# A change to a kernel

A Trainium2 kernel in Tile. Each change is traced through the code before it is run; then its result is given, and at the end why.

## The inputs

From the reference program:

~~~python
D_MODEL = 1024
BATCH = 1
SEQ = 512
DEPTH = 2
N_MIXERS = 2
HEAD_DIM = 64
ROPE_THETA = 10000.0
NORM_EPS = 1e-6
NSA_HEADS = 16
NSA_KV_HEADS = 4
CMP_LEN = 32
CMP_STRIDE = 16
CMP_HIDDEN = 256
SLC_LEN = 64
SLC_TOPK = 16
WIN_LEN = 512
FORCE_BONUS = 1e4
SLC_Q_CHUNK = 16
NSA_IN_DIM = NSA_HEADS * HEAD_DIM + 6 * NSA_KV_HEADS * HEAD_DIM + 3 * NSA_HEADS
SWA_HEADS = 16
SWA_KV_HEADS = 2
SWA_WINDOW = 128
SWA_IN_DIM = SWA_HEADS * HEAD_DIM + 2 * SWA_KV_HEADS * HEAD_DIM
Q_BLOCK = 128
D_FF = 2816
CONV_WIDTH = 3
N_A = (DEPTH + 1) // 2
N_B = DEPTH // 2
N_MIXERS_2 = 4
ROPE_THETA_2 = 500000.0
LN_EPS = 1e-5
RMS_EPS = 1e-6
MAX_POS_OFFSET = 4096
DIFF_HEADS = 8
DIFF_HEAD_DIM = 64
FOX_HEADS = 16
FOX_HEAD_DIM = 64
MLA_HEADS = 16
MLA_NOPE = 64
MLA_ROPE = 32
MLA_V = 64
MLA_Q_RANK = 384
MLA_KV_RANK = 256
MOBA_HEADS = 16
MOBA_HEAD_DIM = 64
MOBA_BLOCK = 256
MOBA_TOPK = 3
MOBA_Q_CHUNK = 32
PARTIAL_ROT = 64 // 4
DEEPNORM_ALPHA = (2 * DEPTH) ** 0.25
def setup_inputs(seed=0):
    out = dict(first_inputs(seed))
    for name, value in second_inputs(seed + 1).items():
        if name != "x":
            out[name + "_2"] = value
    return out
def setup_inputs(seed=0):
    import zlib
    import numpy as np
    out = dict(_drawn_inputs(seed))
    spreads = {}
    factors = {'nsa_cmp_pe': 5.905,
     'nsa_gate_b': 3.392,
     'swa_sinks': 2.851,
     'ffn_conv_b': 3.724,
     'norm_mix': 5.32,
     'norm_final': 2.709,
     'diff_lambda_q1_2': 200.0,
     'diff_lambda_q2_2': 8.0,
     'diff_lambda_k2_2': 8.0,
     'diff_subln_g_2': 117.378,
     'ffn_conv_b_2': 8.0,
     'swa_b_o': 8.0,
     'diff_lambda_k1_2': 8.0}
    for name, (base, spread) in spreads.items():
        noise = np.random.default_rng([zlib.crc32(name.encode()), seed]).standard_normal(out[name].shape)
        drawn = base * np.exp(spread * noise) if base else spread * noise
        out[name] = __import__('jax').numpy.asarray(drawn.astype(out[name].dtype))
    for name, factor in factors.items():
        out[name] = (out[name] * factor).astype(out[name].dtype)
    return out
~~~

## The kernel

This version passes the check below. Parts that the changes do not touch are left out, as marked.

~~~python
# ... lines 1 to 3 stand in the diff
import concourse.tile as tile
from concourse import mybir
F32 = mybir.dt.float32
F32R = mybir.dt.float32r
I32 = mybir.dt.int32
AF = mybir.ActivationFunctionType
OP = mybir.AluOpType
AX = mybir.AxisListType
PSUM = bass.MemoryType.PSUM
P = 128
T = 512
D = 1024
KD = 8
NF = 22
BIG = -1.0e30
ALPHA = math.sqrt(2.0)
# ... lines 20 to 25 stand in the diff
    want, live = [None, None], [True, True]
    while live[0] or live[1]:
        ok = [live[i] and (want[i] is None or want[i] in marks) for i in range(2)]
        assert ok[0] or ok[1], want
        if ok[0] and ok[1]:
            i = 0 if done[0] / total[0] <= done[1] / total[1] else 1
# ... lines 32 to 34 left out
        try:
            v = next(gens[i])
# ... lines 37 to 47 left out
    for _ in gen:
# ... lines 49 to 56 left out
    for _, w, u, k in sorted(events):
# ... lines 58 to 78 left out
NCOLS = _n
class Weights:
    def __init__(self, nc, pool, rb, hb):
        self.nc, self.pool, self.rb, self.hb = nc, pool, rb, hb
        self.plan = []
        self.raw, self.split = {}, {}
        self.nl = self.ns = self.nu = 0
    def add(self, ap, pool=False):
        self.plan.append((ap, pool))
    def load(self):
        ap, _ = self.plan[self.nl]
        n = ap.shape[-1]
        t = self.pool.tile([P, 1024], F32, name="wraw", tag="wraw", bufs=self.rb)
        self.nc.sync.dma_start(t[:, :n], ap)
        self.raw[self.nl] = (t, n)
        self.nl += 1
    def _split(self):
        t, n = self.raw.pop(self.ns)
        hi = self.pool.tile([P, 1024], F32R, name="whi", tag="whi", bufs=self.hb)
        lo = self.pool.tile([P, 1024], F32R, name="wlo", tag="wlo", bufs=self.hb)
        self.nc.scalar.copy(hi[:, :n], t[:, :n])
        eng = self.nc.gpsimd if self.plan[self.ns][1] else self.nc.vector
        eng.tensor_tensor(out=lo[:, :n], in0=t[:, :n], in1=hi[:, :n].bitcast(F32), op=OP.subtract)
        self.split[self.ns] = (hi, lo)
# ... lines 103 to 105 left out
    def next(self):
        while self.nl < min(self.rb, len(self.plan)) :
            self.load()
        while self.ns < min(self.nu + self.hb, len(self.plan)):
            self._split()
        r = self.split.pop(self.nu)
# ... lines 112 to 121 stand in the diff
        self.W = Weights(nc, self.wp, 3, 3)
        self.plan()
        c = self.const
        self.x = c.tile([P, KD, T], F32, name="x")
        self.cols = c.tile([P, NCOLS], F32, name="cols")
        self.ident = c.tile([P, P], F32, name="ident")
        self.tri = c.tile([P, T], F32, name="tri")
        self.ones = c.tile([P, 4], F32, name="ones")
        nc.scalar.dma_start(self.cols, I["cols"])
        self.W.load()
        for k in range(KD):
            (nc.sync if k % 2 else nc.scalar).dma_start(self.x[:, k, :], I["xT"][k])
        self.W.load()
        nc.gpsimd.dma_start(self.ident, I["ident"])
        nc.gpsimd.dma_start(self.tri, I["tri"])
# ... lines 137 to 145 stand in the diff
        o = COLS[name] + i
        return self.cols[:, o:o + n]
    def eps(self, e):
        return self.col({1e-6: "eps6", 1e-5: "eps5"}[e])
    def proj(self, ps, h, M=P):
        yield from self.proj_w(ps, h, self.W.next(), M, slice(0, T))
    def proj_w(self, ps, h, w, M, sl):
# ... lines 153 to 161 stand in the diff
        for sl in HALVES:
            for (ps, M), w in zip(todo, ws):
                _run(self.proj_w(ps, h, w, M, sl))
    def split_h(self, h, k, src, g=None):
        nc = self.nc
        hh, hl = h
        if g is None:
            nc.scalar.copy(hh[:, k], src)
            nc.vector.tensor_tensor(out=hl[:, k], in0=src, in1=hh[:, k].bitcast(F32), op=OP.subtract)
        else:
            nc.scalar.activation(hh[:, k], src, AF.Copy, scale=g)
            nc.vector.scalar_tensor_tensor(hl[:, k], src, g, hh[:, k].bitcast(F32), op0=OP.mult, op1=OP.subtract)
    def new_h(self):
        return (self.hp.tile([P, KD, T], F32R, name="hh", tag="hh", bufs=1),
                self.hp.tile([P, KD, T], F32R, name="hl", tag="hl", bufs=1))
    def acc_sq(self, acc, src, first):
        nc = self.nc
        if first:
            nc.scalar.activation(acc, src, AF.Square)
        else:
            s = self.hp.tile([P, T], F32, name="sq", tag="sq", bufs=2)
# ... lines 183 to 190 stand in the diff
        u = self.sm.tile([P, n], F32, name="u" + tag, tag="u" + tag, bufs=2)
# ... lines 192 to 195 left out
        for _ in range(3):
# ... lines 197 to 199 left out
            a = r
# ... lines 201 to 208 stand in the diff
        self.col_sum(acc, ones, tag, ps)
# ... lines 210 to 212 left out
    def rstd_rep(self, acc, eps=1e-6):
        r = self.rstd_of(acc, self.ones[:, 0:2], eps, "t", "n")
        ps = self.replicate(r, "t")
# ... lines 216 to 218 left out
    def softmax_tile(self, ps, W, mask, init, pt, nm, sm):
        nc = self.nc
        nc.vector.tensor_tensor_reduce(out=pt, in0=ps, in1=mask, scale=-0.125, scalar=init,
                                       op0=OP.add, op1=OP.min, accum_out=nm)
        nc.scalar.activation(pt, pt, AF.Exp, bias=nm, scale=-1.0, accum_out=sm)
    def causal_steps(self, qs, slot, kh, kl, st, norm, mask=None, scale=None):
        nc = self.nc
        pt = self.ap.tile([P, 1280], F32, name="pt", tag="pt", bufs=self.npt)
# ... lines 227 to 229 left out
        st["pt"] = pt
        def tiles(ts):
# ... lines 232 to 243 stand in the diff
                    src = ps[:, o:o + W]
                    o += W
                    dst = pt[:, OFF[t]:OFF[t] + W]
                    c = slice(t, t + 1)
                    if mask is None:
                        nc.vector.tensor_tensor_reduce(out=dst, in0=src, in1=self.tri[:, 384 - t * P:512], scale=-0.125,
                                                       scalar=3.0e38, op0=OP.add, op1=OP.min, accum_out=nm[:, c])
                    else:
                        mask(src, t, W, dst, nm[:, c])
                    nc.scalar.activation(dst, dst, AF.Exp, bias=nm[:, c], scale=-1.0, accum_out=sm[:, c])
                cs = slice(ts[-1], ts[0] + 1)
                nc.vector.reciprocal(rc[:, cs], sm[:, cs])
                if scale is not None:
                    nc.vector.tensor_scalar(rc[:, cs], rc[:, cs], scale, None, op0=OP.mult)
                for t in ts:
                    norm(t, pt[:, OFF[t]:OFF[t] + (t + 1) * P], rc[:, t:t + 1])
                return sum(2 * (t + 1) * 54 for t in ts)
            return f
        return [tiles([3]), tiles([2]), tiles([1, 0])]
    def transpose_steps(self, st):
        nc = self.nc
        st["T"] = {}
        def grp(js):
            def f():
# ... lines 268 to 279 stand in the diff
                nc.scalar.copy(hi[:, :w], bank[:, :w])
                nc.vector.tensor_tensor(out=lo[:, :w], in0=bank[:, :w], in1=hi[:, :w].bitcast(F32), op=OP.subtract)
                for j in js:
                    st["T"][j] = (hi, lo, st["T"][j][2])
                return n * 110
            return f
        return [grp([0]), grp([1, 3]), grp([2])]
    def pv_steps(self, st, o, vs, first, last):
        def grp(js, f0, l0):
            def f():
                c = 0
                for j in js:
                    hi, lo, off = st["T"][j]
# ... lines 293 to 301 left out
    def qstack(self, src, psum=False):
        nc = self.nc
        eng = nc.vector if psum else nc.gpsimd
        qs = self.ap.tile([P, 2, T], F32R, name="qs", tag="qs", bufs=self.nqs)
        nc.scalar.copy(qs[0:64, 0], src[0:64])
        nc.scalar.copy(qs[64:128, 1], src[64:128])
        eng.tensor_tensor(out=qs[64:128, 0], in0=src[0:64], in1=qs[0:64, 0].bitcast(F32), op=OP.subtract)
        eng.tensor_tensor(out=qs[0:64, 1], in0=src[64:128], in1=qs[64:128, 1].bitcast(F32), op=OP.subtract)
# ... lines 310 to 315 left out
            kh = self.kv.tile([P, T], F32R, name="kh", tag=self.ktag, bufs=self.nk)
            kl = self.kv.tile([P, T], F32R, name="kl", tag=self.ktag, bufs=self.nk)
# ... lines 318 to 323 left out
    def rope(self, ps, C, S, mask, bias=None):
# ... lines 325 to 339 left out
    def rope_sum(self, ps, C, S, mask, bias=None):
# ... lines 341 to 343 left out
    def plan(self):
        I, W = self.I, self.W
# ... lines 346 to 391 left out
    def prep(self, k, gain):
        xk = self.x[:, k]
        self.split_h(self.h, k, xk, self.col(gain, k))
# ... lines 395 to 398 left out
    def out_first(self, parts, need, each):
        yield ("need", need)
        for m in range(8):
            ps = self.bank("mm")
# ... lines 403 to 426 stand in the diff
    def o_split(self, o):
        nc = self.nc
        oh = self.kv.tile([P, T], F32R, name="oh", tag=self.ktag, bufs=self.nk)
        ol = self.kv.tile([P, T], F32R, name="ol", tag=self.ktag, bufs=self.nk)
        nc.scalar.copy(oh, o)
        nc.vector.tensor_tensor(out=ol, in0=o, in1=oh.bitcast(F32), op=OP.subtract)
        return oh, ol
    def o_merge(self, bank, dst):
# ... lines 435 to 438 left out
    def nsa(self):
        nc, I = self.nc, self.I
        with ExitStack() as st:
            self.kv = st.enter_context(self.tc.tile_pool(name="nsa_kv", bufs=1))
# ... lines 443 to 450 left out
            KC = kv.tile([P, 2, 4, 32], F32R, name="KC")
# ... lines 452 to 458 left out
                self.ap = ap = pre.enter_context(self.tc.tile_pool(name="nsa_hd", bufs=1))
                self.npt, self.nqs = 3, 2
                cm = ap.tile([P, 4, 2, 32], F32R, name="cm")
# ... lines 462 to 485 left out
        def each(m, ps, sl=None):
# ... lines 487 to 489 left out
    def _nsa_pre(self, ap, C, S, VT, gates, KC, VC, mask, K):
        nc, I = self.nc, self.I
# ... lines 492 to 500 left out
        for i in (0, 4, 5, 6, 7):
# ... lines 502 to 509 left out
            else:
                if i < 6:
                    m, s = self.rope(ps, C, S, mask)
                for a in range(2):
                    for par in range(2):
                        src = slice(a * 64, a * 64 + 64)
                        dst = slice(par * 64, par * 64 + 64)
                        if i < 6:
                            nc.vector.tensor_tensor(out=Ek[dst, 2 * (i - 4) + a], in0=m[src, par::2],
                                                    in1=s[src, par::2], op=OP.add)
                        else:
                            nc.vector.tensor_tensor(out=Ev[dst, 2 * (i - 6) + a], in0=ps[src, par::2],
                                                    in1=rep[src, par::2], op=OP.mult)
        banks = [self.bank("mm"), self.bank("mm"), self.bank("o"), self.bank("o")]
        hh, hl = self.h
        for c in range(4):
            wh, wl = self.W.next()
            for j in range(4):
                t = slice(j * P, (j + 1) * P)
# ... lines 529 to 537 stand in the diff
            nc.vector.scalar_tensor_tensor(VT[:, j, :, 64:128], src, r[:, j:j + 1], VT[:, j, :, 0:64].bitcast(F32),
                                           op0=OP.mult, op1=OP.subtract)
        ps = self.bank("mm")
        _run(self.proj(ps, self.h, M=48))
        z = ap.tile([P, T], F32, name="z", tag="rw", bufs=1)[:48]
        nc.vector.tensor_tensor(out=z, in0=ps[:48], in1=rep[:48], op=OP.mult)
        nc.vector.tensor_scalar(z, z, self.col("gateb")[:48], -87.0, op0=OP.add, op1=OP.max)
        nc.scalar.activation(z, z, AF.Exp, scale=-1.0)
        pst = self.bank("t")
        for t in range(4):
            nc.tensor.transpose(pst[:, t * 48:(t + 1) * 48], z[:, t * P:(t + 1) * P], self.ident[:48, :48])
# ... lines 549 to 552 left out
        for n, E in enumerate((Ek, Ev)):
            dst = psh[:124, n * 256:(n + 1) * 256]
            for half in range(2):
# ... lines 556 to 560 left out
                pb = pe.rearrange("p (l a b) -> p l a b", a=1, b=1).to_broadcast([P, 8, 4, 31])
# ... lines 562 to 564 left out
                Bh2 = Bh.rearrange("p l g c -> p l (g c)")
                Bl2 = Bl.rearrange("p l g c -> p l (g c)")
                for c in range(2):
                    wh, wl = self.W.next()
                    for i in range(4):
# ... lines 570 to 578 stand in the diff
        nc.scalar.copy(hx, psh[:124])
        nc.vector.tensor_scalar(hu, hu, 0.044715, 1.0, op0=OP.mult, op1=OP.add)
        nc.vector.tensor_tensor(out=hu, in0=hu, in1=hx, op=OP.mult)
        nc.scalar.activation(hu, hu, AF.Tanh, scale=math.sqrt(2.0 / math.pi))
# ... lines 583 to 585 left out
        for i in range(4):
            nc.tensor.transpose(pst[:, i * 124:(i + 1) * 124], hx[:, i * P:(i + 1) * P], self.ident[:124, :124])
# ... lines 588 to 591 left out
        src = pst[:, :496].rearrange("p (a b) -> p a b", b=124)
# ... lines 593 to 599 left out
        src = psk[:64, :124].rearrange("p (a b) -> p a b", b=31)
# ... lines 601 to 608 left out
        src = psv[:32, :256].rearrange("p (a b) -> p a b", b=64)
# ... lines 610 to 612 left out
    def _nsa_heads(self, ap, K, VT, gates, KC, VC, cm, idr, qs, parts):
# ... lines 614 to 616 left out
        def cmp_scores(p):
            def f():
                g = p // 2
                bank = self.bank("s")
# ... lines 621 to 630 stand in the diff
                nc.vector.tensor_reduce(out=mx, in_=pf, op=OP.max, axis=AX.X)
                nc.vector.tensor_scalar(mx, mx, -1.0e20, None, op0=OP.max)
                cf = pc.rearrange("p t h c -> p (t h) c")
                mb = mx.rearrange("p (a b) -> p a b", b=1).to_broadcast([P, 8, 32])
                nc.vector.tensor_tensor(out=cf, in0=pf, in1=mb, op=OP.subtract)
                nc.scalar.activation(cf, cf, AF.Exp, scale=0.125)
# ... lines 637 to 640 left out
                nc.vector.reciprocal(s2, s2)
                nc.vector.tensor_tensor(out=sc, in0=sc, in1=gates[:, :, 6 * p:6 * p + 6:3], op=OP.mult)
                fb = s2.rearrange("p (a b) -> p a b", b=1).to_broadcast([P, 8, 32])
                nc.gpsimd.tensor_tensor(out=cf, in0=cf, in1=fb, op=OP.mult)
                info["pc", p] = pc
                return 1200
            return f
        def cmp_transpose(p):
# ... lines 649 to 656 stand in the diff
                nc.vector.tensor_tensor(out=lo, in0=bank[:64], in1=hi.bitcast(F32), op=OP.subtract)
                info["pt", p] = (hi, lo)
                return 440
            return f
        def qk(u, go):
            i, b = u // 2, u % 2
            p, a, g = i // 2, i % 2, i // 4
            first = a == 0 and b == 0
            if not go:
                return 4 if first else 3
            st = info[u] = {}
# ... lines 668 to 671 left out
        def tpv(u, go):
            i, b = u // 2, u % 2
            p, a, g = i // 2, i % 2, i // 4
            first = a == 0 and b == 0
# ... lines 676 to 704 left out
    def ffn(self, i, rms, each):
        nc = self.nc
        with ExitStack() as st:
            fp = st.enter_context(self.tc.tile_pool(name=f"ffn{i}", bufs=1))
            gh = fp.tile([P, NF, T], F32R, name="gh")
            gl = fp.tile([P, NF, T], F32R, name="gl")
# ... lines 711 to 713 left out
            for f in range(NF):
# ... lines 715 to 717 left out
                else:
                    _run(self.proj(pa, self.h))
                    if f == 0:
                        _, rep = self.rstd_rep(self.acc)
# ... lines 722 to 732 left out
                nc.scalar.activation(th, y, AF.Tanh, scale=0.5)
# ... lines 734 to 739 left out
                    nc.vector.scalar_tensor_tensor(u, pu, 0.5, y, op0=OP.mult, op1=OP.mult)
# ... lines 741 to 752 stand in the diff
                            ws.append(self.W.next())
# ... lines 754 to 762 stand in the diff
        nc, I = self.nc, self.I
        with ExitStack() as st:
            self.kv = kv = st.enter_context(self.tc.tile_pool(name="swa_kv", bufs=1))
# ... lines 766 to 808 left out
            def first(m, ps):
# ... lines 810 to 813 left out
            def qk(i, go):
# ... lines 815 to 818 left out
                def tiles(ts):
                    def f():
                        if not box:
                            box["pt"] = ap.tile([P, 896], F32, name="pt", tag="pt", bufs=3)
                            box["nm"] = self.sm.tile([P, 4], F32, name="nm", tag="nm", bufs=6)
                            box["sm"] = self.sm.tile([P, 4], F32, name="sm", tag="sm", bufs=6)
# ... lines 825 to 830 stand in the diff
                            q = qs[p][:, a, t * P:(t + 1) * P]
                            src[t] = ps[:, (t % 2) * 256:][:, :W]
# ... lines 833 to 838 stand in the diff
                            d = box["pt"][:, WO[t]:WO[t] + W]
                            self.softmax_tile(src[t], W, wm[:, 256 - W:], nsk[:, i:i + 1], d,
                                              box["nm"][:, t:t + 1], box["sm"][:, t:t + 1])
                        sl = slice(ts[0], ts[-1] + 1)
                        e = e[:, sl]
                        nc.scalar.activation(e, box["nm"][:, sl], AF.Exp, bias=sk[:, i:i + 1])
                        nc.vector.tensor_tensor(out=e, in0=e, in1=box["sm"][:, sl], op=OP.add)
                        nc.vector.reciprocal(e, e)
                        for n, t in enumerate(ts):
                            W = 256 if t else 128
# ... lines 849 to 853 left out
            def tpv(i, go):
# ... lines 855 to 858 left out
                def trans(js):
                    def f():
# ... lines 861 to 863 left out
                        lo = ap.tile([P, T], F32R, name="ptl", tag="ptl", bufs=3)
                        for j in js:
                            box[j] = (hi, lo, n * P)
# ... lines 867 to 875 stand in the diff
                        return n * 110
                    return f
                def pv(js, first):
                    def f():
                        if first:
                            box["o"] = self.bank("o")
                        for j in js:
                            hi, lo, off = box[j]
                            w = 256 if j < 3 else 128
                            for n, part in enumerate((hi, lo)):
# ... lines 886 to 889 left out
                def end():
# ... lines 891 to 906 left out
        self.nc.vector.scalar_tensor_tensor(xm, xm, ALPHA, ps, op0=OP.mult, op1=OP.add)
    def ln_rest(self, i, whole, last=False):
        nc = self.nc
        def each(m, ps, sl=slice(0, T)):
# ... lines 911 to 932 left out
    def layer_norm(self, i, sl, x7, sq7, last):
        nc = self.nc
        ps = self.bank("t")
        ones = self.ones[:, 0:2]
# ... lines 937 to 951 left out
        for c, col in enumerate((r, mu)):
# ... lines 953 to 956 left out
        if not last:
            hh, hl = self.h
        for k in range(KD):
# ... lines 960 to 969 left out
            else:
                nc.vector.tensor_tensor(out=hl[:, k, sl], in0=xk, in1=hh[:, k, sl].bitcast(F32), op=OP.subtract)
    def values_tok(self, evac):
        hh, hl = self.h
        for half in range(2):
            banks = [self.bank("mm"), self.bank("mm"), self.bank("o"), self.bank("o")]
            for c in range(4):
                wh, wl = self.W.next()
                for j in range(4):
                    t = slice(j * P, (j + 1) * P)
# ... lines 980 to 988 stand in the diff
                evac(half, j, banks[j])
    def diff(self):
        nc, I = self.nc, self.I
        with ExitStack() as st:
            self.kv = kv = st.enter_context(self.tc.tile_pool(name="diff_kv", bufs=1))
# ... lines 994 to 999 left out
            with self.tc.tile_pool(name="diff_pre", bufs=1) as pp:
# ... lines 1001 to 1029 left out
            VH, VL = [], []
# ... lines 1031 to 1105 left out
                    of = ap.tile([P, T], F32, name="of", tag="of", bufs=1)
                    nc.vector.scalar_tensor_tensor(of, o(), g08, rr, op0=OP.mult, op1=OP.mult)
                    oh = kv.tile([P, T], F32R, name="oh", tag="vt", bufs=16)
                    ol = kv.tile([P, T], F32R, name="ol", tag="vt", bufs=16)
# ... lines 1110 to 1122 left out
    def fox(self):
        nc, I = self.nc, self.I
        with ExitStack() as st:
            self.kv = kv = st.enter_context(self.tc.tile_pool(name="fox_kv", bufs=1))
# ... lines 1127 to 1200 left out
            def tpv(i, go):
# ... lines 1202 to 1209 left out
                def end():
# ... lines 1211 to 1213 left out
                    if a == 1:
                        oh = kv.tile([P, T], F32R, name="oh", tag="vt", bufs=16)
                        ol = kv.tile([P, T], F32R, name="ol", tag="vt", bufs=16)
# ... lines 1217 to 1222 left out
                return [t[0], t[1], v[0], t[2], v[1], v[2], end]
            def heads():
                return _pipeline(16, qk, tpv, self.lag, lambda i: f"q{i // 2}" if i % 2 == 0 else None,
                                 lambda i: f"pair{i // 2}" if i % 2 else None,
                                 lambda i: f"o{i // 2}" if i % 2 else None)
            _merge(heads(), 16 * 3300.0, gen_b(), 15 * 5184.0 + KA * 8 * 648.0, 3.0 * 3300.0)
            self.new_stage()
            self.out_rest(parts, self.ln_rest(2, False), True)
    def dump(self, i):
        if self.dbg is not None:
# ... lines 1233 to 1238 stand in the diff
        for k in range(KD):
# ... lines 1240 to 1242 left out
        if upto < 2:
# ... lines 1244 to 1246 left out
        if upto < 3:
# ... lines 1248 to 1263 left out
        self.ffn(3, False, self.ln_rest(3, True, last=True))
# ... lines 1265 to 1284 left out
    idx = (lane // 32) * 16 + lane % 16
# ... lines 1286 to 1297 left out
    I = dict(_constants())
# ... lines 1299 to 1313 left out
    q, kc, vc, ks, vs, kw, vw, gt = np.split(w, np.cumsum([1024] + [256] * 6), axis=1)
    ks, kw, kc, q = heads(ks), heads(kw), heads(kc), heads(q)
# ... lines 1316 to 1360 left out
    cols = np.zeros((P, NCOLS), f)
# ... lines 1362 to 1394 left out
    I = {n: nc.dram_tensor(f"in_{n}", a.shape, mybir.dt.from_np(a.dtype), kind="ExternalInput").ap()
         for n, a in arrays.items()}
# ... lines 1397 to 1402 left out
~~~

## The check

Each version is built for the chip and then run in the instruction-level simulator with its race detector on. The run must end, and the outputs must be finite and agree with the reference within bounds. A version can fail by a data race, a semaphore race, a deadlock, NaN or inf, wrong values, a read of memory that it has not written, or a refusal by the build. The simulator fills memory that was never written with NaN and refuses most reads of bytes that still belong to an earlier tile. Tile gives a tile its slot at its first write; tiles of one tag take their slots in the order in which the code first writes them, while other ready work may be reordered; a deadlock over slots is found when the kernel is built.

## Change 1, to the kernel above

~~~diff
--- before.py
+++ after.py
@@ -1,3 +1,4 @@
+import heapq
 import math
 from contextlib import ExitStack
 import concourse.bass as bass
@@ -20,6 +21,313 @@
 OFF = [0, 128, 384, 768]
 HALVES = [slice(0, 256), slice(256, 512)]
 KA = 5
+class View:
+    def __init__(self, tile, ops, p, idx):
+        self.tile, self.ops, self.p, self.idx = tile, ops, p, idx
+    def __getitem__(self, key):
+        key = key if isinstance(key, tuple) else (key,)
+        p0, p1, _ = key[0].indices(self.p[1] - self.p[0])
+        return View(self.tile, self.ops + [("__getitem__", (key,), {})], (self.p[0] + p0, self.p[0] + p1),
+                    self.idx[tuple(key[1:])])
+    def bitcast(self, dt):
+        return View(self.tile, self.ops + [("bitcast", (dt,), {})], self.p, self.idx)
+    def to_broadcast(self, shape):
+        return View(self.tile, self.ops + [("to_broadcast", (shape,), {})], self.p, self.idx)
+    def rearrange(self, pattern, **sizes):
+        left, right = [_axes(s) for s in pattern.split("->")]
+        dims = {}
+        for names, n in zip(left[1:], self.idx.shape):
+            rest, unknown = n, None
+            for a in names:
+                if a in sizes:
+                    rest //= sizes[a]
+                else:
+                    unknown = a
+            for a in names:
+                dims[a] = sizes.get(a, rest) if a != unknown else rest
+        flat = [a for names in left[1:] for a in names]
+        order = [a for names in right[1:] for a in names]
+        x = self.idx.reshape([dims[a] for a in flat]).transpose([flat.index(a) for a in order])
+        x = x.reshape([math.prod(dims[a] for a in names) for names in right[1:]])
+        return View(self.tile, self.ops + [("rearrange", (pattern,), sizes)], self.p, x)
+    def region(self):
+        if self.tile.psum:
+            return (0, P, 0, 1 << 20)
+        return (*self.p, int(self.idx.min()), int(self.idx.max()) + 1)
+    def real(self):
+        a = self.tile.real()
+        for name, args, kw in self.ops:
+            a = getattr(a, name)(*args, **kw)
+        return a
+def _axes(s):
+    out, group = [], None
+    for tok in s.replace("(", " ( ").replace(")", " ) ").split():
+        if tok == "(":
+            group = []
+        elif tok == ")":
+            out.append(group)
+            group = None
+        elif group is None:
+            out.append([tok])
+        else:
+            group.append(tok)
+    return out
+class VTile:
+    def __init__(self, pool, shape, dtype, name, tag, bufs):
+        self.pool, self.shape, self.dtype, self.name, self.bufs = pool, shape, dtype, name, bufs
+        self.tag = pool.tags.setdefault(tag or name, Tag(bufs))
+        self.tagname = tag or name
+        self.psum = pool.space is not None
+        self.order = None
+        self.reads, self.writes, self.users = [], [], 0
+        self.handle, self.placed = None, False
+    def real(self):
+        if self.handle is None:
+            self.handle = self.pool.handle.tile(self.shape, self.dtype, name=self.name, tag=self.tagname, bufs=self.bufs)
+        return self.handle
+class Tag:
+    def __init__(self, bufs):
+        self.n = self.next = 0
+        self.free = [0.0] * bufs
+class Pool:
+    def __init__(self, rec, name, bufs, space):
+        self.rec, self.name, self.bufs, self.space = rec, name, bufs, space
+        self.tags, self.handle, self.left, self.after = {}, None, 0, []
+    def tile(self, shape, dtype, name, tag=None, bufs=None):
+        import numpy as np
+        t = VTile(self, shape, dtype, name, tag, bufs or self.bufs)
+        return View(t, [], (0, shape[0]), np.arange(math.prod(shape[1:])).reshape(shape[1:]))
+    def __enter__(self):
+        self.after = list(self.rec.closed)
+        self.rec.pools.append(self)
+        return self
+    def __exit__(self, *a):
+        self.rec.closed.append(self)
+class Op:
+    __slots__ = ("eng", "dur", "late", "deps", "outs", "left", "calls", "key", "first", "last", "pools", "ready", "alt", "start")
+ENGINES = ("tensor", "vector", "scalar", "gpsimd", "sync")
+WRITES = ("out", "accum_out")
+class Engine:
+    def __init__(self, rec, name):
+        self.rec, self.name = rec, name
+    def __getattr__(self, method):
+        def call(*args, **kw):
+            self.rec.record(self.name, method, args, kw)
+        return call
+class Recorder:
+    def __init__(self, nc, tc):
+        self.nc, self.tc = nc, tc
+        self.pools, self.closed, self.ops, self.open_group = [], [], [], None
+        for e in ENGINES:
+            setattr(self, e, Engine(self, e))
+    def tile_pool(self, name, bufs=1, space=None):
+        return Pool(self, name, bufs, space)
+    @staticmethod
+    def _size(v):
+        return v.idx.size if isinstance(v, View) else 0
+    def cost(self, eng, method, args, kw):
+        views = [a for a in list(args) + list(kw.values()) if isinstance(a, View)]
+        out = kw.get("out", args[0] if args else None)
+        n = max([self._size(v) for k, v in list(enumerate(args)) + list(kw.items()) if isinstance(v, View) and k != "accum_out"] + [1])
+        psum = any(v.tile.psum for v in views)
+        cols = sum(1 for k, v in kw.items() if k in ("bias", "scale") and isinstance(v, View))
+        if eng == "tensor":
+            if method == "transpose":
+                return 109.0
+            w = self._size(out)
+            f32 = args[1].tile.dtype == F32 if len(args) > 1 else False
+            return max(w / 2.4 + 2.0, 54.0) * 4.0 if f32 else max(w / 2.4 + 2.0, 107.0 if w <= 128 else 54.0)
+        if eng == "vector":
+            if method == "reciprocal":
+                return (6.0 * n + 66.0) / 0.96
+            if method in ("tensor_scalar", "tensor_copy", "memset") and not psum:
+                return (n / 2.0 + 66.0) / 0.96
+            return (n + 66.0) / 0.96
+        if eng == "scalar":
+            return (n + (64.0 if psum else 112.0)) / 1.2 + 93.0 * cols + (93.0 if "accum_out" in kw else 0.0)
+        if eng == "gpsimd":
+            if method == "tensor_scalar":
+                return 330.0 + n / 1.2
+            if method == "tensor_tensor":
+                return 150.0 + 2.1 * n
+            return 100.0 + 3.4 * n
+        return 60.0
+    def group(self):
+        return _Group(self)
+    def record(self, eng, method, args, kw):
+        if method == "dma_start":
+            dma = True
+        else:
+            dma = False
+        out = kw.get("out", args[0] if args else None)
+        writes = [v for v in (out, kw.get("accum_out")) if isinstance(v, View)]
+        reads = [v for v in list(args) + list(kw.values()) if isinstance(v, View) and all(v is not w for w in writes)]
+        if self.open_group is not None and self.open_group.op is not None:
+            op = self.open_group.op
+            assert op.eng == eng
+        else:
+            op = Op()
+            op.eng, op.dur, op.late, op.deps, op.outs, op.calls = eng, 0.0, 0.0, {}, [], []
+            op.key = len(self.ops)
+            op.first, op.last, op.pools, op.alt, op.ready = [], [], set(), None, 0.0
+            self.ops.append(op)
+            if self.open_group is not None:
+                self.open_group.op = op
+        op.calls.append((eng, method, args, kw))
+        if dma:
+            op.dur += 60.0 if eng == "sync" else 100.0
+            op.late = 2200.0
+            for v in (args[0], args[1]):
+                if isinstance(v, View):
+                    op.late += self._size(v) * 4 * P / 330.0
+                    break
+        else:
+            op.dur += self.cost(eng, method, args, kw)
+        for v in reads:
+            t, r = v.tile, v.region()
+            for o, w in t.writes:
+                if o is not op and _hits(r, w):
+                    op.deps[o.key] = True
+            t.reads.append((op, r))
+        for v in writes:
+            t, r = v.tile, v.region()
+            for o, w in t.writes:
+                if o is not op and _hits(r, w):
+                    op.deps.setdefault(o.key, False)
+            for o, w in t.reads:
+                if o is not op and _hits(r, w):
+                    op.deps.setdefault(o.key, False)
+            t.reads = [(o, w) for o, w in t.reads if o is op or not _covers(r, w)]
+            t.writes = [(o, w) for o, w in t.writes if not _covers(r, w)] + [(op, r)]
+        for v in reads + writes:
+            t = v.tile
+            op.pools.add(t.pool)
+            if t.order is None:
+                t.order = t.tag.n
+                t.tag.n += 1
+                op.first.append(t)
+            if not op.last or t not in op.last:
+                op.last.append(t)
+            t.users += 0 if getattr(t, "lastop", None) is op else 1
+            t.lastop = op
+    def schedule(self, slack=120.0):
+        ops = self.ops
+        for op in ops:
+            for k in op.deps:
+                ops[k].outs.append(op)
+            op.left = len(op.deps)
+            for p in op.pools:
+                p.left += 1
+        left = {id(t): t.users for op in ops for t in op.first}
+        cand = {e: [] for e in ENGINES}
+        free = {e: 0.0 for e in ENGINES}
+        for op in ops:
+            if not op.left:
+                cand[op.eng].append(op)
+        inf = float("inf")
+        def when(op):
+            s = max(free[op.eng], op.ready)
+            for t in op.last:
+                if t.placed:
+                    continue
+                g = t.tag
+                if g.next != t.order or not g.free:
+                    return inf
+                if g.free[0] > s:
+                    s = g.free[0]
+            for p in op.pools:
+                for q in p.after:
+                    if q.left:
+                        return inf
+            return s
+        def pick(e):
+            best, start = None, inf
+            lo = inf
+            seen = []
+            for op in cand[e]:
+                s = when(op)
+                if s < inf:
+                    seen.append((s, op))
+                    lo = min(lo, s)
+            for s, op in seen:
+                if s <= lo + slack and (best is None or op.key < best.key):
+                    best, start = op, s
+            return start, best
+        order, todo = [], len(ops)
+        now = {e: pick(e) for e in ENGINES}
+        dma_free = 0.0
+        while todo:
+            e = min(ENGINES, key=lambda x: now[x][0])
+            start, op = now[e]
+            assert op is not None, "stuck"
+            cand[e].remove(op)
+            end = start + op.dur
+            free[e] = end
+            op.start = start
+            order.append(op)
+            todo -= 1
+            done = end
+            if op.late:
+                done = max(end, dma_free) + op.late
+                dma_free = done - 2200.0
+            for t in op.last:
+                if not t.placed:
+                    t.placed = True
+                    heapq.heappop(t.tag.free)
+                    t.tag.next += 1
+            for t in op.last:
+                left[id(t)] -= 1
+                if not left[id(t)]:
+                    heapq.heappush(t.tag.free, done + 130.0)
+            for p in op.pools:
+                p.left -= 1
+            for o in op.outs:
+                raw = o.deps[op.key]
+                if o.eng == e and not op.late:
+                    r = end + (0.0 if e == "tensor" or not raw else 127.0)
+                else:
+                    r = done + (200.0 if "tensor" in (e, o.eng) else 130.0)
+                o.ready = max(o.ready, r)
+                o.left -= 1
+                if not o.left:
+                    cand[o.eng].append(o)
+            now = {x: pick(x) for x in ENGINES}
+        return order
+    def emit(self, order):
+        stack, opened = [], 0
+        for op in order:
+            last = max(self.pools.index(p) for p in op.pools)
+            while opened <= last:
+                p = self.pools[opened]
+                opened += 1
+                while stack and stack[-1][0] in p.after:
+                    stack.pop()[1].__exit__(None, None, None)
+                cm = self.tc.tile_pool(name=p.name, bufs=p.bufs, **({"space": p.space} if p.space else {}))
+                p.handle = cm.__enter__()
+                stack.append((p, cm))
+            for eng, method, args, kw in op.calls:
+                args = [a.real() if isinstance(a, View) else a for a in args]
+                kw = {k: a.real() if isinstance(a, View) else a for k, a in kw.items()}
+                getattr(getattr(self.nc, eng), method)(*args, **kw)
+            args = kw = None
+            for t in op.last:
+                t.users -= 1
+                if not t.users:
+                    t.handle = None
+        while stack:
+            stack.pop()[1].__exit__(None, None, None)
+class _Group:
+    def __init__(self, rec):
+        self.rec, self.op = rec, None
+    def __enter__(self):
+        assert self.rec.open_group is None
+        self.rec.open_group = self
+    def __exit__(self, *a):
+        self.rec.open_group = None
+def _hits(a, b):
+    return a[0] < b[1] and b[0] < a[1] and a[2] < b[3] and b[2] < a[3]
+def _covers(a, b):
+    return a[0] <= b[0] and b[1] <= a[1] and a[2] <= b[2] and b[3] <= a[3]
 def _merge(gen_a, ta, gen_b, tb, lead=0.0):
     marks = set()
     gens, total, done = [gen_a, gen_b], [ta, tb], [lead, 0.0]
@@ -112,10 +420,12 @@
         self.nu += 1
         return r
 class Kernel:
-    lag = 0.6
+    lag = 1.0
+    nbanks = dict(mm=2, s=2, t=2, o=2)
     def __init__(self, ctx, tc, I, out, dbg=None):
-        self.ctx, self.tc, self.nc, self.I, self.out, self.dbg = ctx, tc, tc.nc, I, out, dbg
-        nc = self.nc
+        self.ctx, self.I, self.out, self.dbg = ctx, I, out, dbg
+        self.nc = nc = Recorder(tc.nc, tc)
+        tc = self.tc = nc
         self.const = ctx.enter_context(tc.tile_pool(name="const", bufs=1))
         self.ps = ctx.enter_context(tc.tile_pool(name="ps", bufs=2, space=PSUM))
         self.wp = ctx.enter_context(tc.tile_pool(name="wp", bufs=1))
@@ -137,9 +447,14 @@
         nc.vector.memset(self.ones[:, 0:2], 1.0 / D)
         nc.vector.memset(self.ones[:, 2:4], 1.0 / P)
     def bank(self, tag):
-        return self.ps.tile([P, T], F32, name="b" + tag, tag=tag, bufs=2)
+        return self.ps.tile([P, T], F32, name="b" + tag, tag=tag, bufs=self.nbanks[tag])
     def mm(self, out, l, r, start, stop):
         self.nc.tensor.matmul(out, l, r, start=start, stop=stop)
+    def mm3(self, out, w, a, start, stop):
+        with self.nc.group():
+            self.mm(out, w[0], a[0], start, False)
+            self.mm(out, w[1], a[0], False, False)
+            self.mm(out, w[0], a[1], False, stop)
     def table(self, name):
         self.nc.scalar.preload_act_table_set(name)
     def col(self, name, i=0, n=1):
@@ -153,9 +468,7 @@
         wh, wl = [a[:, :KD * M].rearrange("p (k m) -> p k m", k=KD) for a in w]
         hh, hl = h
         for k in range(KD):
-            self.mm(ps[:M, sl], wh[:, k], hh[:, k, sl], k == 0, False)
-            self.mm(ps[:M, sl], wl[:, k], hh[:, k, sl], False, False)
-            self.mm(ps[:M, sl], wh[:, k], hl[:, k, sl], False, k == KD - 1)
+            self.mm3(ps[:M, sl], (wh[:, k], wl[:, k]), (hh[:, k, sl], hl[:, k, sl]), k == 0, k == KD - 1)
             yield 648
     def proj_halves(self, todo, h):
         ws = [self.W.next() for _ in todo]
@@ -183,8 +496,9 @@
             nc.scalar.activation(s, src, AF.Square)
             nc.vector.tensor_tensor(out=acc, in0=acc, in1=s, op=OP.add)
     def col_sum(self, src, ones, name, ps):
-        for i in range(4):
-            self.mm(ps[:, 2 * i:2 * i + 2], src[:, i * P:(i + 1) * P], ones, True, True)
+        with self.nc.group():
+            for i in range(4):
+                self.mm(ps[:, 2 * i:2 * i + 2], src[:, i * P:(i + 1) * P], ones, True, True)
     def rsqrt(self, v, n, tag):
         nc = self.nc
         y = self.sm.tile([P, n], I32, name="y" + tag, tag="y" + tag, bufs=2)
@@ -201,8 +515,9 @@
         return r
     def replicate(self, col, tag, out=None):
         ps = self.bank(tag)
-        for i in range(4):
-            self.mm(ps[:, i * P:(i + 1) * P], col[:, i:i + 1].to_broadcast([P, P]), self.ident, True, True)
+        with self.nc.group():
+            for i in range(4):
+                self.mm(ps[:, i * P:(i + 1) * P], col[:, i:i + 1].to_broadcast([P, P]), self.ident, True, True)
         return ps
     def rstd_of(self, acc, ones, eps, bank, tag):
         ps = self.bank(bank)
@@ -232,12 +547,13 @@
             def f():
                 ps = self.bank("s")
                 o = 0
-                for t in ts:
-                    W = (t + 1) * P
-                    q = qs()[:, slot, t * P:(t + 1) * P]
-                    self.mm(ps[:, o:o + W], q, kh()[:, :W], True, False)
-                    self.mm(ps[:, o:o + W], q, kl()[:, :W], False, True)
-                    o += W
+                with nc.group():
+                    for t in ts:
+                        W = (t + 1) * P
+                        q = qs()[:, slot, t * P:(t + 1) * P]
+                        self.mm(ps[:, o:o + W], q, kh()[:, :W], True, False)
+                        self.mm(ps[:, o:o + W], q, kl()[:, :W], False, True)
+                        o += W
                 o = 0
                 for t in ts:
                     W = (t + 1) * P
@@ -268,12 +584,13 @@
                 bank = self.bank("t")
                 pt = st["pt"]
                 n = 0
-                for j in js:
-                    st["T"][j] = (None, None, n * P)
-                    for t in range(j, 4):
-                        nc.tensor.transpose(bank[:, n * P:(n + 1) * P],
-                                            pt[:, OFF[t] + j * P:OFF[t] + (j + 1) * P], self.ident)
-                        n += 1
+                with nc.group():
+                    for j in js:
+                        st["T"][j] = (None, None, n * P)
+                        for t in range(j, 4):
+                            nc.tensor.transpose(bank[:, n * P:(n + 1) * P],
+                                                pt[:, OFF[t] + j * P:OFF[t] + (j + 1) * P], self.ident)
+                            n += 1
                 hi = self.ap.tile([P, T], F32R, name="pth", tag="pth", bufs=3)
                 lo = self.ap.tile([P, T], F32R, name="ptl", tag="ptl", bufs=3)
                 w = n * P
@@ -403,24 +720,19 @@
             wh, wl = [a[:, :KA * P].rearrange("p (k m) -> p k m", k=KA) for a in self.W.next()]
             for k in range(KA):
                 oh, ol = parts[k]
-                self.mm(ps, wh[:, k], oh, k == 0, False)
-                self.mm(ps, wl[:, k], oh, False, False)
-                self.mm(ps, wh[:, k], ol, False, k == KA - 1)
+                self.mm3(ps, (wh[:, k], wl[:, k]), (oh, ol), k == 0, k == KA - 1)
                 yield 648
             each(m, ps)
     def out_rest(self, parts, each, halves=False):
         n = KD - KA
         for c in range(4):
             wh, wl = [a[:, :2 * n * P].rearrange("p (m k c) -> p m k c", m=2, k=n) for a in self.W.next()]
-            banks = [self.bank("mm"), self.bank("mm")]
             for sl in (HALVES if halves and c == 3 else [slice(0, T)]):
                 for i in range(2):
-                    ps = banks[i]
+                    ps = self.bank("mm" if sl.start == 0 else "o")
                     for k in range(n):
                         oh, ol = parts[KA + k]
-                        self.mm(ps[:, sl], wh[:, i, k], oh[:, sl], k == 0, False)
-                        self.mm(ps[:, sl], wl[:, i, k], oh[:, sl], False, False)
-                        self.mm(ps[:, sl], wh[:, i, k], ol[:, sl], False, k == n - 1)
+                        self.mm3(ps[:, sl], (wh[:, i, k], wl[:, i, k]), (oh[:, sl], ol[:, sl]), k == 0, k == n - 1)
                     each(2 * c + i, ps, sl)
     def add_first(self, m, ps):
         self.nc.vector.tensor_tensor(out=self.x[:, m], in0=ps, in1=self.x[:, m], op=OP.add)
@@ -529,9 +841,7 @@
                 for kk in range(2):
                     k = 2 * c + kk
                     a, b = wh[:, kk * T:(kk + 1) * T], wl[:, kk * T:(kk + 1) * T]
-                    self.mm(banks[j], hh[:, k, t], a, k == 0, False)
-                    self.mm(banks[j], hh[:, k, t], b, False, False)
-                    self.mm(banks[j], hl[:, k, t], a, False, k == 7)
+                    self.mm3(banks[j], (hh[:, k, t], hl[:, k, t]), (a, b), k == 0, k == 7)
         for j in range(4):
             src = banks[j].rearrange("p (s d) -> p s d", d=64)
             nc.scalar.activation(VT[:, j, :, 0:64], src, AF.Copy, scale=r[:, j:j + 1])
@@ -570,9 +880,7 @@
                         l = 4 * c + i
                         a, b = wh[:, i * 256:(i + 1) * 256], wl[:, i * 256:(i + 1) * 256]
                         first, last = half == 0 and l == 0, half == 1 and l == 7
-                        self.mm(dst, Bh2[:, l], a, first, False)
-                        self.mm(dst, Bh2[:, l], b, False, False)
-                        self.mm(dst, Bl2[:, l], a, False, last)
+                        self.mm3(dst, (Bh2[:, l], Bl2[:, l]), (a, b), first, last)
         hx = ap.tile([P, T], F32, name="hx", tag="rm", bufs=2)[:124]
         hu = ap.tile([P, T], F32, name="hu", tag="rs", bufs=1)[:124]
         nc.scalar.activation(hu, psh[:124], AF.Square)
@@ -621,10 +929,11 @@
                 ps = bank[:, :256].rearrange("p (t h c) -> p t h c", t=4, h=2)
                 self.mm(bank[:, :256], idr, cm.rearrange("p t h c -> p (t h c)"), True, False)
                 for t in range(4):
-                    for h in range(2):
-                        q = qs[p][:, h, t * P:(t + 1) * P]
-                        self.mm(ps[:, t, h], q, KC[:, 0, g], False, False)
-                        self.mm(ps[:, t, h], q, KC[:, 1, g], False, t == 3 and h == 1)
+                    with nc.group():
+                        for h in range(2):
+                            q = qs[p][:, h, t * P:(t + 1) * P]
+                            self.mm(ps[:, t, h], q, KC[:, 0, g], False, False)
+                            self.mm(ps[:, t, h], q, KC[:, 1, g], False, t == 3 and h == 1)
                 pc = ap.tile([P, 4, 2, 32], F32, name="pc", tag="pc", bufs=2)
                 mx = self.sm.tile([P, 8], F32, name="mx", tag="mx", bufs=2)
                 pf = ps.rearrange("p t h c -> p (t h) c")
@@ -649,8 +958,9 @@
             def f():
                 pc = info.pop(("pc", p))
                 bank = self.bank("t")
-                for t in range(4):
-                    nc.tensor.transpose(bank[:64, t * P:(t + 1) * P], pc[:, t].rearrange("p h c -> p (h c)"), self.ident)
+                with nc.group():
+                    for t in range(4):
+                        nc.tensor.transpose(bank[:64, t * P:(t + 1) * P], pc[:, t].rearrange("p h c -> p (h c)"), self.ident)
                 hi = ap.tile([P, T], F32R, name="pch", tag="pth", bufs=3)[:64]
                 lo = ap.tile([P, T], F32R, name="pcl", tag="ptl", bufs=3)[:64]
                 nc.scalar.copy(hi, bank[:64])
@@ -741,12 +1051,12 @@
                 nc.scalar.copy(gh[:, f], u)
                 nc.vector.tensor_tensor(out=gl[:, f], in0=u, in1=gh[:, f].bitcast(F32), op=OP.subtract)
             for m in range(8):
-                ps = self.bank("mm")
                 if m == 0:
                     self.new_stage()
                 ws = []
                 halves = m == 7 and not rms
                 for sl in (HALVES if halves else [slice(0, T)]):
+                    ps = self.bank("mm" if sl.start == 0 else "o")
                     f = 0
                     for i, n in enumerate((8, 7, 7)):
                         if len(ws) < 3:
@@ -754,9 +1064,7 @@
                         wh, wl = ws[i]
                         for c in range(n):
                             a, b = wh[:, c * P:(c + 1) * P], wl[:, c * P:(c + 1) * P]
-                            self.mm(ps[:, sl], a, gh[:, f, sl], f == 0, False)
-                            self.mm(ps[:, sl], b, gh[:, f, sl], False, False)
-                            self.mm(ps[:, sl], a, gl[:, f, sl], False, f == NF - 1)
+                            self.mm3(ps[:, sl], (a, b), (gh[:, f, sl], gl[:, f, sl]), f == 0, f == NF - 1)
                             f += 1
                     each(m, ps, sl)
     def swa(self):
@@ -825,6 +1133,8 @@
                         c = 0
                         ps = self.bank("s")
                         src = {}
+                        grp = nc.group()
+                        grp.__enter__()
                         for t in ts:
                             lo = max(t - 1, 0) * P
                             W = (t + 1) * P - lo
@@ -833,6 +1143,7 @@
                             self.mm(src[t], q, K[g][0][:, lo:lo + W], True, False)
                             self.mm(src[t], q, K[g][1][:, lo:lo + W], False, True)
                             c += 2 * W / 2.4
+                        grp.__exit__()
                         e = self.sm.tile([P, 4], F32, name="es", tag="es", bufs=4)
                         for t in ts:
                             W = 256 if t else 128
@@ -867,9 +1178,10 @@
                             blocks = [box["pt"][:, WO[j] + (128 if j else 0):][:, :P]]
                             if j < 3:
                                 blocks.append(box["pt"][:, WO[j + 1]:WO[j + 1] + P])
-                            for b in blocks:
-                                nc.tensor.transpose(bank[:, n * P:(n + 1) * P], b, self.ident)
-                                n += 1
+                            with nc.group():
+                                for b in blocks:
+                                    nc.tensor.transpose(bank[:, n * P:(n + 1) * P], b, self.ident)
+                                    n += 1
                         w = n * P
                         nc.scalar.copy(hi[:, :w], bank[:, :w])
                         nc.vector.tensor_tensor(out=lo[:, :w], in0=bank[:, :w], in1=hi[:, :w].bitcast(F32), op=OP.subtract)
@@ -980,9 +1292,7 @@
                     for kk in range(2):
                         k = 2 * c + kk
                         a, b = wh[:, kk * T:(kk + 1) * T], wl[:, kk * T:(kk + 1) * T]
-                        self.mm(banks[j], hh[:, k, t], a, k == 0, False)
-                        self.mm(banks[j], hh[:, k, t], b, False, False)
-                        self.mm(banks[j], hl[:, k, t], a, False, k == 7)
+                        self.mm3(banks[j], (hh[:, k, t], hl[:, k, t]), (a, b), k == 0, k == 7)
                 if half == 0 and c == 0:
                     yield
             for j in range(4):
@@ -1233,6 +1543,11 @@
             for k in range(KD):
                 self.nc.sync.dma_start(self.dbg[i, k], self.x[:, k])
     def build(self, upto=9):
+        self.stages(upto)
+        order = self.nc.schedule()
+        with self.nc.tc.manual_schedule():
+            self.nc.emit(order)
+    def stages(self, upto):
         self.hp = self.ctx.enter_context(self.tc.tile_pool(name="hp", bufs=1))
         self.sm = self.ctx.enter_context(self.tc.tile_pool(name="sm", bufs=1))
         self.new_stage()
~~~

### Trace

1. Hunks in order.
- `import heapq`.
- New `View`, `VTile`, `Tag`, `Pool`, `Op`, `Engine`, `Recorder`, `_Group`, `_hits`, `_covers`: record, list-schedule, re-emit.
- `lag` 0.6 to 1.0; `nbanks`; `self.nc` and `self.tc` become the recorder.
- `bank` takes `bufs=self.nbanks[tag]`; `mm3` groups three matmuls.
- `proj_w`, `out_first`, `values_tok`, the two NSA matmul loops: `mm3`.
- `col_sum`, `replicate`, causal scores, compressed scores, sliding scores and transposes: `group()`.
- `out_rest` and `ffn`: one bank per half, tag "mm" for the first, "o" for the second.
- `build`: `stages`, `schedule`, then `emit` under `manual_schedule`.

2. Does an in-place operation lose its dependence? In `activation(pt, pt, AF.Exp, ...)` both arguments are one `View`, so `all(v is not w for w in writes)` drops the read. The write still scans `t.writes` and `t.reads` and does `op.deps.setdefault(o.key, False)`. The earlier writer stays a predecessor; only the 127 ns estimate is lost. The order holds.

3. Does pruning lose a dependence? `_covers` works on bounding boxes. A strided write could erase an earlier write to the columns between. Before pruning, the new writer takes a dependence on everything that `_hits`, and any covered box is also hit. A later reader reaches the old writer through the new one. For PSUM every region is `(0, P, 0, 1 << 20)`: writes chain, each reader depends on the latest write, and the next write depends on the reads. Closed by transitivity.

4. Do accumulation groups survive reordering? For `proj_w` with k=0, 3 and 7, the `mm3` operations all write the same tile and form a chain. start=True occurs only in the first matmul at k=0, stop only in the third at k=7. Two groups share `psh`, at columns 0:256 and 256:512. The Trainium skill, page on PSUM, states that a start clears the written bits of the whole 2 KiB bank in the written quadrants. The whole-bank region forces n=0's last half to precede n=1's start, so no partial sum loses its bits.

5. Operand order of `mm3`. In `proj_w`, `w=(wh,wl)` and `a=(hh,hl)` give wh·hh, wl·hh, wh·hl. In `values_tok`, w=(hh,hl) and a=(a,b) give hh·a, hl·a, hh·b. The old order was hh·a, hh·b, hl·a: the same three terms. In the compressed MLP, Bh·a, Bl·a, Bh·b replace Bh·a, Bh·b, Bl·a. Only rounding order changes.

6. `View` arithmetic. For `wh[:, :KD*M].rearrange("p (k m) -> p k m", k=KD)` with M=48, the index has 384 entries; k=8 leaves m=48. For "p (a b) -> p a b", b=1, a=8 and b=1. For "p t h c -> p (t h) c" with 4,2,32, the shape is (8,32). `ps[:, 256:][:, :W]` holds columns 256 on. A broadcast keeps the smaller index, which still bounds the bytes read. `real()` replays the recorded operations on the true tile. These agree.

7. Can the schedule get stuck on slots? First touches set `t.order`, and `g.next != t.order` keeps that order within each tag. Take the earliest unscheduled operation: its predecessors are done, older tiles of its tag are placed, and their last uses are as in the recorded sequence. If that sequence fits the slots, it can advance. One operation first touching two tiles of one tag would wait for ever. `kh`/`kl` and `oh`/`ol` share a tag, but a copy writes the first and a subtract the second, after the copy. None of the printed calls does this.

8. Does the recorded sequence itself fit with `lag` 1.0? `_pipeline` is left out. The printed allotments are `npt` 3, `nqs` 2 and pth/ptl 3. `lag` 1.0 needs about three `pt` tiles, though the exact interleaving is not shown. This stays a small open risk.

9. Banks for halves. In `out_rest` with c=3, the first half gives i=0,1 tag "mm" and the second gives i=0,1 tag "o". Only `ps[:, 256:512]` of the latter is written, and `each(..., sl)` receives that slice. `ffn` at m=7 does likewise. The evacuation lines of `ln_rest` are left out; it was already called by half, where a full read after the first half would have met incomplete columns. Banks total 2+2+2+2 = 8, which is all PSUM has.

10. Pool life. `Pool.__enter__` copies the closed list; `when` returns inf while any `q.left` in it is nonzero. `emit` pops closed pools from the stack top before opening the next. Opening pools in between is safe, since their `after` lists are contained in the later one. Nesting stays last-in first-out and the space peak stays that of the old nesting.

11. Handles. `users` rises once per operation and tile, and falls once per entry in `op.last`; the two match, so a handle is cleared only after the final use. A tile is not created again under the same name.

12. Does every operation have a pool? `emit` takes `max(self.pools.index(p) for p in op.pools)`. `preload_act_table_set(name)` has no view, so a call of `table` would give an empty set and an exception at build. No printed line calls `table`; the callers, if any, are left out. The suspicion can neither be closed nor carried to a failure.

13. Groups. `mm3` inside an open group would trip the assertion; the printed group bodies call `mm` or `transpose` only, all on tensor. The compressed-score group for t=3 keeps its stop at h=1.

14. Weighing: dependences, accumulation and pools hold, and semaphores remain with the framework, so reordering alone should not race. The riskiest new access is the reordered write to a recycled PSUM bank, closed by `op.deps` together with `g.free` and `g.next`. The residual doubts are the empty pool set for `table`, which would be a build failure, and the lag. The forecast is a pass.

Verdict before the run: it passes the check (chance of passing: 66 in 100).

### Result

The version passed the check.

## Why change 1 passed

A near version deadlocked:

~~~text
DeadlockException: Deadlock detected!
Tile wraw_1317 (needed by I-1318, InstDMACopy from kernel.py::307) is waiting for a slot of tag 'wraw' (without tag= or offset=, a tile's tag is its name) of pool 'wp' (bufs=3); all of that tag's slots are held by wraw_1020, wraw_839, wraw_920.
Tile pt_1140 (needed by I-1142, InstCustomDveAnt from kernel.py::307) is waiting for a slot of tag 'pt' (without tag= or offset=, a tile's tag is its name) of pool 'nsa_hd' (bufs=3); all of that tag's slots are held by pt_1031, pt_1066, pt_991.
[cut]
~~~

From that version to this one:

~~~diff
--- before.py
+++ after.py
@@ -81,5 +81,5 @@
         self.order = None
         self.reads, self.writes, self.users = [], [], 0
-        self.handle = None
+        self.handle, self.placed = None, False
     def real(self):
         if self.handle is None:
@@ -228,5 +228,7 @@
         def when(op):
             s = max(free[op.eng], op.ready)
-            for t in op.first:
+            for t in op.last:
+                if t.placed:
+                    continue
                 g = t.tag
                 if g.next != t.order or not g.free:
@@ -269,7 +271,9 @@
                 done = max(end, dma_free) + op.late
                 dma_free = done - 2200.0
-            for t in op.first:
-                heapq.heappop(t.tag.free)
-                t.tag.next += 1
+            for t in op.last:
+                if not t.placed:
+                    t.placed = True
+                    heapq.heappop(t.tag.free)
+                    t.tag.next += 1
             for t in op.last:
                 left[id(t)] -= 1
~~~

Several recorded operations can write disjoint parts of one tile with no dependence between them. The steps `tiles([3])`, `tiles([2])` and `tiles([1, 0])` each let a vector reduce write its own columns of one `pt`. Only the first recorded of them has that tile in `op.first`. Tile gives the slot at the first write in emitted order, so the slot test must apply to whichever write is scheduled first.

Here `when` walks `op.last`, skips tiles with `t.placed`, and otherwise demands `g.next == t.order` and a free slot. The scheduling loop then sets `t.placed` and takes the slot.

The near version walked `op.first` only. With every `pt` slot taken, the first recorded writer got `inf`, while a later writer of the same tile passed unchecked and could be emitted early. The message fits: `pt_1140` waits in `nsa_hd` with all 3 slots held by `pt_1031`, `pt_1066` and `pt_991`, and `wraw_1317` waits as well. Which operation ran ahead is not named; a second or third column write of a `pt` is likely. The `wraw` wait is likely part of the same cycle. The deciding rule comes from the code and the checker's rule on first writes, not from a skill page.

On a chip. No chip run of this version is shown, and a pass in the simulator leaves that open.

The trace in hindsight. The forecast was right. Step 7 came nearest: it used `g.next != t.order` and argued from the earliest unscheduled operation. It did not ask whether an operation other than the recorded first toucher can write the tile first, nor name `t.placed` and the loop over `op.last`. Step 14 cites `g.free` and `g.next` with the same gap. The trace's counts hold: 384 entries for M=48, 8 banks, the `mm3` products. 

The result settles step 8's doubt about `lag`, which rested on the left-out `_pipeline`, and step 12's doubt: an operation with an empty pool set would have failed at `max(...)`. Step 9 rested on left-out `ln_rest` lines.

To carry over. When a kernel's operations are recorded and list-scheduled, check that slot order and slot count are tested at whichever operation touches a tile first in the new order, especially where independent operations fill separate parts of one tile.
